# A change to a kernel

A Trainium2 kernel in Tile for eight cores. Each change is traced through the code before it is run; then its result is given, and at the end why.

## The inputs

From the reference program:

~~~python
D_MODEL = 1024
BATCH = 1
SEQ = 1024
DEPTH = 2
CTX_LEN = 256
GRID_W = 64
ROPE_BASE = 10000.0
Q_BLOCK = 128
RMS_EPS = 1e-6
LN_EPS = 1e-5
A_WIDTH = 512
A_KERNEL = 31
B_HEADS = 4
B_HEAD_DIM = 64
B_V_DIM = 2 * B_HEAD_DIM
B_QK_COLS = B_HEADS * 2 * B_HEAD_DIM
B_WIDTH = B_HEADS * B_V_DIM
AB_IN = 2 * A_WIDTH + 2 * B_QK_COLS + B_WIDTH
AB_OUT = A_WIDTH + B_WIDTH
C_HEADS = 16
C_NOPE = 64
C_ROPE = 32
C_V = 64
C_Q_RANK = 768
C_KV_RANK = 256
C_IN = C_Q_RANK + C_KV_RANK + C_ROPE
FFN_HIDDEN = 2816
FFN_KERNEL = 3
N_EVEN = (DEPTH + 1) // 2
N_ODD = DEPTH // 2
kernel_name = 'hybrid_conv_diffattn_mla_dit_trunk'
_drawn_inputs = setup_float32
def setup_float32(seed: int = 0) -> dict:
    key = jax.random.key(0)
    ks = iter(jax.random.split(key, 40))
    def nrm(shape, scale):
        return jax.random.normal(next(ks), shape, jnp.float32) * scale
    def gain(shape):
        return 1.0 + nrm(shape, 0.05)
    D = D_MODEL
    F = FFN_HIDDEN
    return {
        'x': nrm((BATCH, SEQ, D), 1.0),
        'c': nrm((BATCH, D), 1.0),
        'ctx': nrm((BATCH, CTX_LEN, D), 1.0),
        'c_ctx': nrm((D,), 1.0),
        'ada_w': nrm((DEPTH, D, 6 * D), 0.5 * D ** -0.5),
        'ada_b': nrm((DEPTH, 6 * D), 0.02),
        'norm_mix_pre': gain((DEPTH, D)),
        'norm_mix_post': gain((DEPTH, D)),
        'norm_ffn_pre': gain((DEPTH, D)),
        'norm_ffn_post': gain((DEPTH, D)),
        'ffn_w_up': nrm((DEPTH, D, 2 * F), D ** -0.5),
        'ffn_conv_w': nrm((DEPTH, FFN_KERNEL, F), FFN_KERNEL ** -0.5),
        'ffn_conv_b': nrm((DEPTH, F), 0.02),
        'ffn_w_down': nrm((DEPTH, F, D), F ** -0.5),
        'ab_w_in': nrm((N_EVEN, D, AB_IN), D ** -0.5),
        'a_conv_w': nrm((N_EVEN, A_KERNEL, A_WIDTH), A_KERNEL ** -0.5),
        'a_conv_b': nrm((N_EVEN, A_WIDTH), 0.02),
        'a_ln_g': gain((N_EVEN, A_WIDTH)),
        'a_ln_b': nrm((N_EVEN, A_WIDTH), 0.02),
        'b_lambda': nrm((N_EVEN, 4, B_HEAD_DIM), 0.1),
        'b_subln': gain((N_EVEN, B_V_DIM)),
        'ab_w_out': nrm((N_EVEN, AB_OUT, D), AB_OUT ** -0.5),
        'c_w_in': nrm((N_ODD, D, C_IN), D ** -0.5),
        'c_q_norm': gain((N_ODD, C_Q_RANK)),
        'c_kv_norm': gain((N_ODD, C_KV_RANK)),
        'c_w_uq': nrm((N_ODD, C_Q_RANK, C_HEADS * (C_NOPE + C_ROPE)), C_Q_RANK ** -0.5),
        'c_w_ukv': nrm((N_ODD, C_KV_RANK, C_HEADS * (C_NOPE + C_V)), C_KV_RANK ** -0.5),
        'c_w_out': nrm((N_ODD, C_HEADS * C_V, D), (C_HEADS * C_V) ** -0.5),
    }
def setup_float32(seed=0):
    import zlib
    import numpy as np
    out = dict(_drawn_inputs(seed))
    spreads = {}
    factors = {'norm_mix_pre': 3.671,
     'norm_ffn_post': 2.856,
     'ffn_conv_b': 7.992,
     'a_conv_b': 7.653,
     'a_ln_g': 5.226,
     'a_ln_b': 8.0,
     'b_lambda': 7.274,
     'b_subln': 3.791,
     'c_q_norm': 8.0,
     'c_kv_norm': 3.805}
    for name, (base, spread) in spreads.items():
        noise = np.random.default_rng([zlib.crc32(name.encode()), seed]).standard_normal(out[name].shape)
        drawn = base * np.exp(spread * noise) if base else spread * noise
        out[name] = jnp.asarray(drawn.astype(out[name].dtype))
    for name, factor in factors.items():
        out[name] = (out[name] * factor).astype(out[name].dtype)
    return out
def setup_inputs():
    return {k: jnp.asarray(v).astype(jnp.bfloat16) for k, v in setup_float32(0).items()}
~~~

## The kernel

This version passes the check below. Parts that the changes do not touch are left out, as marked.

~~~python
import numpy as np
import concourse.bass as bass
import concourse.tile as tile
# ... lines 4 to 9 stand in the diff
P = 128
GROUPS = [list(range(8))]
RMS_EPS = 1e-6
LN_EPS = 1e-5
LAMBDA_INIT = 0.2
def input_shard_spec():
    return {"ada_w": (None, None, ("core_a", "core_b", "hbm"))}
def rope_tables(dim, pos_rows, pos_cols):
    half = dim // 4
    inv = 10000.0 ** (-np.arange(half, dtype=np.float64) / half)
    ar = inv[:, None] * pos_rows[None, :]
    ac = inv[:, None] * pos_cols[None, :]
    ang = np.concatenate([ar, ar, ac, ac], axis=0)
    return np.cos(ang).astype(np.float32), np.sin(ang).astype(np.float32)
def rot_matrix(dim):
    half = dim // 4
    m = np.zeros((dim, dim), np.float32)
# ... lines 27 to 43 left out
    r0[64:, 64:] = rot_matrix(64)
    r1 = np.zeros((128, 32), np.float32)
    r1[64:96] = rot_matrix(32)
    cst = nc.inline_tensor(np.concatenate([np.eye(128, dtype=np.float32), r0, r1], 1), name="csts")
    em = np.ones((8, 2), np.float32)
    em[0, 0] = 0.0
    em[7, 1] = 0.0
    emt = nc.inline_tensor(em, name="edge_mask")
    from contextlib import ExitStack
    with ExitStack() as es:
        body(tc, nc, ins, out, pid, tab0, tab1, cst, emt, es)
def body(tc, nc, ins, out, pid, tab0, tab1, cst, emt, es):
    cp = es.enter_context(tc.sbuf_pool(name="cp", bufs=1))
    wp = es.enter_context(tc.sbuf_pool(name="wp", bufs=7))
    pp = es.enter_context(tc.psum_pool(name="pp", bufs=2))
    uid = [0]
    def nm(s):
# ... lines 61 to 71 stand in the diff
    def act(o, i, f, **k):
        nc.scalar.activation(o, i, f, **k)
    def coll(outt, send, pattern, key):
        with tc.collective(replica_groups=GROUPS, shared_outs=[outt], sems=1) as cc:
            (recv,) = cc.sems
            kw = {key: pattern}
            inc = cc.remote_dma_broadcast_einops(outt, send, remote_sem=recv, **kw)
            cc.wait_inc(recv, 16, acquire=[outt])
    cstf = cp.tile([P, 288], F32, name="cstf")
# ... lines 81 to 90 stand in the diff
    onesf = cp.tile([P, 128], F32, name="onesf")
    nc.vector.memset(onesf[:], 1.0)
    crow = cp.tile([16, 128], BF, name="crow")
    nc.scalar.dma_start(out=crow[0:8, :], in_=ins["c"][0, :].rearrange("(a b) -> a b", b=128))
    nc.scalar.dma_start(out=crow[8:16, :], in_=ins["c_ctx"][:].rearrange("(a b) -> a b", b=128))
    NV = 768
    ada_slots = []
    for l in range(2):
        pair = []
        for h in range(2):
            w = wslot()
            v = w[:, 0:4 * NV].rearrange("p (k n) -> p k n", n=NV)
            pair.append((w, v))
        ada_slots.append(pair)
    def load_ada(l):
        src = ins["ada_w"][l].rearrange("(h k p) n -> h p k n", p=128, h=2)
        for h in range(2):
            nc.sync.dma_start(out=ada_slots[l][h][1], in_=src[h])
    load_ada(0)
    vrow = cp.tile([P, 4, 128], BF, name="vrow")
    nc.vector.memset(vrow[:], 0.0)
    lrow = cp.tile([16, 64], BF, name="lrow")
# ... lines 113 to 123 left out
    vload("qn", 1, 77, ins["c_q_norm"][0].rearrange("(a b) -> a b", b=128), 6)
# ... lines 125 to 130 left out
    VOFF["acw"] = 128 + 86
# ... lines 132 to 135 left out
    edge = cp.tile([P, 2], F32, name="edge")
    nc.gpsimd.dma_start(out=edge[:], in_=emt[bass.ds(pid, 1), :].to_broadcast([P, 2]))
    pb_cm = tc.sbuf_pool(name="pb", bufs=1)
    pb = pb_cm.__enter__()
    pa_cm = tc.sbuf_pool(name="pa", bufs=1)
    pa = pa_cm.__enter__()
    win = pa.tile([P, 8, 384], BF, name="win")
    wsrc = ins["ab_w_in"][0].rearrange("(k p) n -> p k n", p=128)
    xt_tiles = []
    for i in range(10):
        t = pa.tile([P, 1024], BF, tag="xt", bufs=4, name=nm("xt"))
        src = ins["ctx"][0, i * 128:(i + 1) * 128, :] if i < 2 else ins["x"][0, (i - 2) * 128:(i - 1) * 128, :]
        nc.sync.dma_start(out=t[:], in_=src)
        xt_tiles.append(t)
# ... lines 150 to 153 left out
    rope = pa.tile([P, 2, 1024], F32, name="rope")
    nc.sync.dma_start(out=rope[:], in_=tab0[:])
    C0 = 166
    xres = cp.tile([P, 8, C0], F32, name="xres")
    xa = pa.tile([P, 1024], BF, name="xa")
    xb = pa.tile([38, 1024], BF, name="xb")
# ... lines 160 to 165 left out
    cT = cp.tile([P, 2, 8], BF, name="cT")
    pt = ps_t(BF)
    nc.tensor.transpose(pt[:, 0:16], crow[:, :], ident[0:16, 0:16])
    csig = cp.tile([P, 16], F32, name="csig")
    act(csig[:], pt[:, 0:16], ACTF.Sigmoid)
    nc.vector.tensor_tensor(cT[:].rearrange("p a b -> p (a b)"), pt[:, 0:16], csig[:], op=ALU.mult)
    vT = cp.tile([P, 512], F32, name="vT")
    pt = ps_t(BF)
    for t in range(4):
        nc.tensor.transpose(pt[:, t * 128:(t + 1) * 128], vrow[:, t, :], ident)
    nc.vector.tensor_copy(vT[:], pt[:, 0:512])
    lT = cp.tile([64, 16], F32, name="lT")
    pt = ps_t(BF)
    nc.tensor.transpose(pt[0:64, 0:16], lrow[:, :], ident[0:16, 0:16])
    nc.vector.tensor_copy(lT[:], pt[0:64, 0:16])
    def vcol(key, i=0, n=1):
        o = VOFF[key] + i
        return vT[:, o:o + n]
    mods = []
    def do_ada(l):
        ps = ps_o()
        for j in range(6):
            for k in range(8):
                nc.tensor.matmul(ps[:, 2 * j:2 * j + 2], lhsT=ada_slots[l][k // 4][1][:, k % 4, j * 128:(j + 1) * 128],
                                 rhs=cT[:, :, k], start=(k == 0), stop=(k == 7))
        send = cp.tile([P, 12], F32, name=f"adas{l}")
        nc.vector.tensor_copy(send[:], ps[:, 0:12])
        raw = cp.tile([P, 8, 12], F32, name=f"adar{l}")
        coll(raw[:], send[:], "R p f -> S p R f", "repeat")
        mod = cp.tile([P, 48, 2], F32, name=f"mod{l}")
        nc.vector.tensor_tensor(mod[:], raw[:].rearrange("p r (j v) -> p (r j) v", v=2),
                                vcol("ada_b", l * 48, 48).unsqueeze(2).to_broadcast([P, 48, 2]), op=ALU.add)
        d = {"mod": mod}
        for nme, m, g, plus in (("s1", 1, "mix_pre", 1.0), ("g1", 2, "mix_post", 0.0), ("s2", 4, "ffn_pre", 1.0), ("g2", 5, "ffn_post", 0.0)):
            t = cp.tile([P, 8, 2], F32, name=f"{nme}_{l}")
            nc.vector.scalar_tensor_tensor(t[:], mod[:, m * 8:m * 8 + 8, :], plus, vcol(g, l * 8, 8).unsqueeze(2).to_broadcast([P, 8, 2]),
                                           op0=ALU.add, op1=ALU.mult)
            d[nme] = t
        d["b1"] = mod[:, 0:8, :]
        d["b2"] = mod[:, 24:32, :]
# ... lines 206 to 212 stand in the diff
    nc.vector.memset(mhalf[:], -0.5)
    for i in range(10):
        xt = xt_tiles[i]
        junk = pa.tile([P, 1024], BF, tag="junk", bufs=2, name=nm("junk"))
        if i % 2 == 0:
            act(junk[:], xt[:], ACTF.Square, accum_out=ssq[:, i:i + 1])
        else:
            nc.vector.scalar_tensor_tensor(junk[:], xt[:], 1.0, xt[:], op0=ALU.mult, op1=ALU.mult, accum_out=ssq[:, i:i + 1])
        nc.vector.tensor_scalar(rst[:, i:i + 1], ssq[:, i:i + 1], 1.0 / 1024, RMS_EPS, op0=ALU.mult, op1=ALU.add)
        nc.gpsimd.tensor_tensor(rst[:, i:i + 1], rst[:, i:i + 1], mhalf[:, 0:1], op=ALU.pow)
        xn = pa.tile([P, 1024], BF, tag="xn", bufs=2, name=nm("xn"))
        nc.vector.tensor_scalar(xn[:], xt[:], rst[:, i:i + 1], None, op0=ALU.mult)
        pt = ps_t(BF)
        for k in range(8):
            nc.tensor.transpose(pt[:, k * 128:(k + 1) * 128], xn[:, k * 128:(k + 1) * 128], ident)
        dst = hxT[:, :, i * 128:(i + 1) * 128]
        srcp = pt[:].rearrange("p (k t) -> p k t", t=128)
        if i % 2 == 0:
# ... lines 231 to 239 stand in the diff
    for k in range(8):
        nc.vector.tensor_scalar(wc[:, k, :], win[:, k, :], M0["s1"][:, k, 1:2], None, op0=ALU.mult)
    pbias = ps_o()
    for ci, cs in enumerate((0, 256)):
# ... lines 244 to 250 stand in the diff
        for k in range(8):
            nc.tensor.matmul(pvb[:, v * 128:(v + 1) * 128], lhsT=b1b[:, k, v:v + 1].to_broadcast([P, 128]), rhs=win[:, k, 128:256],
                             start=(k == 0), stop=(k == 7))
    nc.vector.tensor_copy(vbias[:].rearrange("p a b -> p (a b)"), pvb[:, 0:256])
    pt = ps_t(BF)
    for k in range(8):
        nc.tensor.transpose(pt[:, k * 128:(k + 1) * 128], xa[:, k * 128:(k + 1) * 128], ident)
    nc.vector.tensor_copy(xres[:, :, 2:130], pt[:].rearrange("p (k t) -> p k t", t=128))
    pt = ps_t(BF)
    for k in range(8):
        nc.tensor.transpose(pt[:, k * 38:(k + 1) * 38], xb[:, k * 128:(k + 1) * 128], ident[0:38, 0:38])
    pv = pt[:, 0:304].rearrange("p (k t) -> p k t", t=38)
# ... lines 263 to 269 stand in the diff
        for k in range(8):
            nc.tensor.matmul(ps[:, 0:n], lhsT=w[:, k, 256:384], rhs=hxT[:, k, c0:c0 + n], start=(k == 0), stop=(k == 7))
        sg = pa.tile([64, 512], F32, tag="sg", bufs=2, name=nm("sg"))
        act(sg[:, 0:n], ps[64:128, 0:n], ACTF.Sigmoid, bias=qab[64:128, 1, v:v + 1])
        def glu(dst, a, b):
            nc.vector.scalar_tensor_tensor(dst, ps[0:64, a:b], qab[0:64, 1, v:v + 1], sg[:, a:b], op0=ALU.add, op1=ALU.mult)
        if c0 == 0:
            glu(u[0:64, 557:557 + 143], 0, 143)
            glu(u[64:128, 542:542 + 143], 113, 256)
        elif c0 == 256:
            glu(u[0:64, 15:527], 0, 512)
            glu(u[64:128, 0:15], 497, 512)
# ... lines 282 to 300 stand in the diff
            tb = pa.tile([P, 512], F32, tag="tb", bufs=2, name=nm("tb"))
            rc = rope[:, 0, c0 - 256:c0 - 256 + 512]
            rs = rope[:, 1, c0 - 256:c0 - 256 + 512]
            nc.gpsimd.tensor_tensor(ta[:], raw[:], rc, op=ALU.mult)
# ... lines 305 to 311 stand in the diff
        ps = ps_o()
        for k in range(8):
            nc.tensor.matmul(ps[:, 0:128], lhsT=hxT[:, k, i * 128:(i + 1) * 128], rhs=w[:, k, 128:256], start=(k == 0), stop=(k == 7))
        nc.vector.tensor_tensor(va[:, i, 0:128], ps[:, 0:128], vbias[:, v, :], op=ALU.add)
# ... lines 316 to 326 stand in the diff
    def conv_x():
        ps = ps_mm()
        for t in range(31):
            nc.tensor.matmul(ps[:], lhsT=diag[:, t, :], rhs=u[:, t:t + 512], start=(t == 0), stop=(t == 30))
        for h in range(2):
            act(usend[:, 4 * h:4 * h + 4, 2:130], ps[64 * h:64 * h + 64, :].rearrange("p (a b) -> p a b", b=128),
                ACTF.Identity, bias=acb[64 * h:64 * h + 64])
    def conv_c():
        ps = ps_mm()
        for t in range(31):
            nc.tensor.matmul(ps[:, 0:128], lhsT=diag[:, t, :], rhs=u[:, 542 + t:542 + t + 128], start=(t == 0), stop=(t == 30))
        for h in range(2):
            act(usend[:, 4 * h:4 * h + 4, 133:165], ps[64 * h:64 * h + 64, 0:128].rearrange("p (a b) -> p a b", b=32),
                ACTF.Identity, bias=acb[64 * h:64 * h + 64])
    def halos(t):
        nc.gpsimd.tensor_copy(t[:, 1:8, 0:2], t[:, 0:7, 128:130])
# ... lines 343 to 404 stand in the diff
        for a in range(0, kts, per):
            m = min(per, kts - a)
            w = wslot()
            v = w[:, 0:m * n].rearrange("p (k n) -> p k n", n=n)
            nc.sync.dma_start(out=v, in_=src[:, a:a + m, :])
            tiles.append(v)
        return lambda k: tiles[k // per][:, k % per, :]
    def load_up(l):
        src = ins["ffn_w_up"][l].rearrange("(k p) n -> p k n", p=128)
        ch = {}
        for c in range(6):
            n = 512 if c < 5 else 256
            for s in range(2):
                w = wslot()
                v = w[:, 0:8 * n].rearrange("p (k n) -> p k n", n=n)
                nc.sync.dma_start(out=v, in_=src[:, :, s * 2816 + c * 512:s * 2816 + c * 512 + n])
# ... lines 421 to 428 left out
    def rstd_from(pool, ps, C, inv_n, eps):
        r = pool.tile([P, C], F32, tag="rstd", bufs=2, name=nm("rstd"))
        nc.vector.tensor_scalar(r[:], ps, inv_n, eps, op0=ALU.mult, op1=ALU.add)
        act(r[:], r[:], ACTF.Ln)
        act(r[:], r[:], ACTF.Exp, scale=-0.5)
        return r
    def post_norm(pool, C, segs_, mm_emit, g, resid):
        yg = pool.tile([P, 8, C], F32, tag="yg", name=nm("yg"))
        sq = pool.tile([P, 8, C], BF, tag="sq", bufs=2, name=nm("sq"))
        st = ps_t()
        for m in range(8):
            ps = mm_emit(m)
            act(sq[:, m, :], ps, ACTF.Square)
# ... lines 442 to 447 left out
            e.tensor_tensor(yg[:, a:b, :], yg[:, a:b, :], r[:].unsqueeze(1).to_broadcast([P, b - a, C]), op=ALU.mult)
            e.tensor_tensor(resid[:, a:b, :], resid[:, a:b, :], yg[:, a:b, :], op=ALU.add)
    def pre_norm(pool, C, segs_, s, b_, resid, h):
        sq = pool.tile([P, 8, C], BF, tag="sq", bufs=2, name=nm("sq"))
        st = ps_t()
        for a, b in ((0, 3), (3, 5), (5, 8)):
            act(sq[:, a:b, :], resid[:, a:b, :], ACTF.Square)
        for m in range(8):
            nc.tensor.matmul(st[:, 0:C], lhsT=ones[:], rhs=sq[:, m, :], start=(m == 0), stop=(m == 7))
        r = rstd_from(pool, st[:, 0:C], C, 1.0 / 1024, RMS_EPS)
        t = pool.tile([P, 8, C], F32, tag="yg", name=nm("pn"))
        for a, b, e in ((0, 3, nc.vector), (3, 5, nc.gpsimd), (5, 8, nc.vector)):
            e.tensor_tensor(t[:, a:b, :], resid[:, a:b, :], r[:].unsqueeze(1).to_broadcast([P, b - a, C]), op=ALU.mult)
            for k in range(a, b):
                for c, d, v in segs_:
                    nc.vector.tensor_scalar(h[:, k, c:d], t[:, k, c:d], s[:, k, v:v + 1], b_[:, k, v:v + 1], op0=ALU.mult, op1=ALU.add)
# ... lines 464 to 470 stand in the diff
            gt = ps[:, 256:256 + C]
            a = pool.tile([P, C - 2], F32, tag="cva", bufs=3, name=nm("cva"))
            act(a[:], gt[:, 1:C - 1], ACTF.Identity, scale=vcol(cw, 22 + j), bias=vcol("cb", cb + j))
            nc.vector.scalar_tensor_tensor(a[:], gt[:, 0:C - 2], vcol(cw, j), a[:], op0=ALU.mult, op1=ALU.add)
# ... lines 475 to 481 stand in the diff
    for r in range(8):
        nc.tensor.matmul(stm[0:64, 0:C0], lhsT=ones[0:64, 0:64], rhs=urecv[:, r, :], start=(r == 0), stop=(r == 7))
    for r in range(8):
        nc.tensor.matmul(stm[0:64, 256:256 + C0], lhsT=ones[0:64, 0:64], rhs=usq[:, r, :], start=(r == 0), stop=(r == 7))
    mu = pm.tile([64, C0], F32, name="mu")
    nc.vector.tensor_scalar(mu[:], stm[0:64, 0:C0], 1.0 / 512, None, op0=ALU.mult)
    var = pm.tile([64, C0], F32, name="var")
    nc.vector.tensor_tensor(var[:], mu[:], mu[:], op=ALU.mult)
    nc.vector.scalar_tensor_tensor(var[:], stm[0:64, 256:256 + C0], 1.0 / 512, var[:], op0=ALU.mult, op1=ALU.subtract)
    nc.vector.tensor_scalar(var[:], var[:], 0.0, LN_EPS, op0=ALU.max, op1=ALU.add)
    act(var[:], var[:], ACTF.Ln)
    act(var[:], var[:], ACTF.Exp, scale=-0.5)
    un = pm.tile([64, 8, C0], F32, name="un")
    nc.vector.tensor_tensor(un[:], urecv[:], mu[:].unsqueeze(1).to_broadcast([64, 8, C0]), op=ALU.subtract)
    nc.vector.tensor_tensor(un[:], un[:], var[:].unsqueeze(1).to_broadcast([64, 8, C0]), op=ALU.mult)
    for r in range(8):
        act(yaT[64 * (r % 2):64 * (r % 2) + 64, r // 2, :], un[:, r, :], ACTF.Silu, scale=lT[:, r:r + 1], bias=lT[:, 8 + r:9 + r])
    lamt = cp.tile([P, 4, 64], BF, name="lamt")
    nc.gpsimd.dma_start(out=lamt[:], in_=ins["b_lambda"][:, :, :].to_broadcast([P, 4, 64]))
    lamp = cp.tile([P, 2, 64], F32, name="lamp")
    nc.vector.tensor_tensor(lamp[:], lamt[:, 0:4:2, :], lamt[:, 1:4:2, :], op=ALU.mult)
    lams = cp.tile([P, 2], F32, name="lams")
    nc.vector.tensor_reduce(lams[:], lamp[:], axis=AX.X, op=ALU.add)
    act(lams[:], lams[:], ACTF.Exp)
    nlam = cp.tile([P, 1], F32, name="nlam")
    nc.vector.tensor_tensor(nlam[:], lams[:, 1:2], lams[:, 0:1], op=ALU.subtract)
    nc.vector.tensor_scalar(nlam[:], nlam[:], -LAMBDA_INIT, None, op0=ALU.add)
    sub8 = cp.tile([P, 1], F32, name="sub8")
    nc.vector.tensor_scalar(sub8[:], vcol("subln"), 1.0 - LAMBDA_INIT, None, op0=ALU.mult)
    yd = pm.tile([P, 4, C0], F32, name="yd")
    nc.vector.scalar_tensor_tensor(yd[:], orecv[:, 1:8:2, :], nlam[:], orecv[:, 0:8:2, :], op0=ALU.mult, op1=ALU.add)
    ydq = pm.tile([P, 4, C0], BF, name="ydq")
    act(ydq[:], yd[:], ACTF.Square)
    rs = pm.tile([P, 4, C0], F32, name="rs")
    for hh in range(2):
        st = ps_t()
        nc.tensor.matmul(st[:, 0:2 * C0], lhsT=ones[:], rhs=ydq[:, 2 * hh:2 * hh + 2, :].rearrange("p a b -> p (a b)"), start=True, stop=True)
# ... lines 519 to 525 stand in the diff
        ps = ps_o()
        for k in range(8):
            rhs = yaT[:, k, :] if k < 4 else ybT[:, k - 4, :]
            nc.tensor.matmul(ps[:, 0:C0], lhsT=wo0(k)[:, m * 128:(m + 1) * 128], rhs=rhs, start=(k == 0), stop=(k == 7))
        return ps[:, 0:C0]
# ... lines 531 to 537 stand in the diff
        nc.vector.tensor_scalar(t[:, :, e1[0]:e1[1]], t[:, :, e1[0]:e1[1]], edge[:, 1:2], None, op0=ALU.mult)
    mask(h0, (0, 2), (130, 132))
    mask(h0, (132, 133), (165, 166))
    pm_cm.__exit__(None, None, None)
    pb_cm.__exit__(None, None, None)
    p2_cm = tc.sbuf_pool(name="p2", bufs=1)
    p2 = p2_cm.__enter__()
    G0 = C0 - 2
    hid0 = p2.tile([P, 22, G0], BF, name="hid0")
    ffn_up(p2, 0, C0, h0, hid0, up0)
    dn0 = load_down(0)
    def mm_dn0(m):
        ps = ps_o()
        for k in range(22):
            nc.tensor.matmul(ps[:, 0:G0], lhsT=dn0(k)[:, m * 128:(m + 1) * 128], rhs=hid0[:, k, :], start=(k == 0), stop=(k == 21))
        return ps[:, 0:G0]
# ... lines 554 to 560 stand in the diff
    wq = load_rows(ins["c_w_uq"][0].rearrange("(k p) n -> p k n", p=128), 6, 1536, 2)
    wkv = p2.tile([P, 2, 2, 128], BF, name="wkv")
    kvsrc = ins["c_w_ukv"][0].rearrange("(k p) n -> p k n", p=128)
    for h in range(2):
        for c in range(2):
            nc.sync.dma_start(out=wkv[:, :, c, h * 64:(h + 1) * 64], in_=kvsrc[:, :, bass.ds(pid * 256 + (h * 128 + c * 64), 64)])
    wo1 = load_rows(ins["c_w_out"][0].rearrange("(k p) n -> p k n", p=128), 8, 1024, 4)
    rp1 = p2.tile([P, 2, 128], F32, name="rp1")
    nc.sync.dma_start(out=rp1[64:96, :, :], in_=tab1[bass.ds(pid, 1), :, :, :].rearrange("a p c t -> (a p) c t"))
    cosb, sinb = rp1[64:96, 0, :], rp1[64:96, 1, :]
    latp = p2.tile([P, 2, 160], F32, name="latp")
    latq = p2.tile([P, 2, 160], BF, name="latq")
    for j in range(2):
        ps = ps_mm()
        for k in range(8):
            nc.tensor.matmul(ps[:, 0:G0], lhsT=ci_w(k)[:, 768 + j * 128:768 + (j + 1) * 128], rhs=h1[:, k, :], start=(k == 0), stop=(k == 7))
        nc.vector.tensor_copy(latp[:, j, 0:128], ps[:, XS])
        nc.vector.tensor_copy(latp[:, j, 128:160], ps[:, CS])
    act(latq[:], latp[:], ACTF.Square)
    st = ps_t()
# ... lines 581 to 594 stand in the diff
    nc.vector.tensor_copy(kps[64:96, 128:160], ps[64:96, CS])
    nc.vector.tensor_copy(kraw[64:96, :], ps[64:96, XS])
    pr = ps_mm()
    nc.tensor.matmul(pr[64:96, 0:128], lhsT=rot1, rhs=kraw[64:96, :], start=True, stop=True)
    kta = p2.tile([P, 128], F32, name="kta")
    ktb = p2.tile([P, 128], F32, name="ktb")
# ... lines 601 to 607 stand in the diff
    cqp = p2.tile([P, 6, 128], F32, name="cqp")
    cqq = p2.tile([P, 6, 128], BF, name="cqq")
    st = ps_t()
    for j in range(6):
        ps = ps_mm()
        for k in range(8):
            nc.tensor.matmul(ps[:, 0:128], lhsT=ci_w(k)[:, j * 128:(j + 1) * 128], rhs=h1[:, k, XS], start=(k == 0), stop=(k == 7))
        nc.vector.tensor_copy(cqp[:, j, :], ps[:, 0:128])
        act(cqq[:, j, :], ps[:, 0:128], ACTF.Square)
# ... lines 617 to 626 stand in the diff
            hd = 4 * g + hh
            for k in range(6):
                nc.tensor.matmul(ps[0:96, hh * 128:(hh + 1) * 128], lhsT=wq(k)[:, hd * 96:(hd + 1) * 96], rhs=cq[:, k, :], start=(k == 0), stop=(k == 5))
# ... lines 630 to 636 stand in the diff
        qa = p2.tile([P, 4, 128], F32, tag="qa", bufs=2, name=nm("qa"))
        qb = p2.tile([P, 4, 128], F32, tag="qb", bufs=2, name=nm("qb"))
# ... lines 639 to 645 stand in the diff
    for c0, r0, rn in ((0, 0, 3), (480, 3, 3), (960, 6, 2)):
        ps = ps_mm()
        n = rn * 160
        for j in range(2):
            wk = wkv[:, j, 0, :]
# ... lines 651 to 659 stand in the diff
        for j in range(2):
# ... lines 661 to 694 stand in the diff
        ps = ps_o()
        for k in range(8):
            nc.tensor.matmul(ps[:, 0:C1], lhsT=wo1(k)[:, m * 128:(m + 1) * 128], rhs=o1[:, k, :], start=(k == 0), stop=(k == 7))
        return ps[:, 0:C1]
    x1 = xres[:, :, 1:131]
# ... lines 700 to 706 stand in the diff
    p3 = es.enter_context(tc.sbuf_pool(name="p3", bufs=1))
    xtok = p3.tile([P, 1024], F32, name="xtok")
    grow = p3.tile([P, 1024], F32, name="grow")
    hid1 = p3.tile([P, 22, 128], BF, name="hid1")
    ffn_up(p3, 1, C1, h2, hid1, up1)
    dn1 = load_down(1)
    for q in range(2):
        pt = ps_t()
        for k in range(4):
            nc.tensor.transpose(pt[:, k * 128:(k + 1) * 128], xres[:, 4 * q + k, 2:130], identf)
        nc.vector.tensor_copy(xtok[:, q * 512:(q + 1) * 512], pt[:])
        pt = ps_t()
        for k in range(4):
            dg = p3.tile([P, 128], F32, tag="dg", bufs=2, name=nm("dg"))
            nc.vector.tensor_scalar(dg[:], identf, M1["g2"][:, 4 * q + k, 0:1], None, op0=ALU.mult)
            nc.tensor.matmul(pt[:, k * 128:(k + 1) * 128], lhsT=onesf[:], rhs=dg[:], start=True, stop=True)
        nc.vector.tensor_copy(grow[:, q * 512:(q + 1) * 512], pt[:])
    act(dum[0:1, 1:2], onesf[0:1, 0:1], ACTF.Ln)
    ys = []
    fs = p3.tile([P, 2], F32, name="fs")
    for q in range(2):
        ps = ps_o()
        for k in range(22):
            nc.tensor.matmul(ps[:], lhsT=hid1[:, k, :], rhs=dn1(k)[:, q * 512:(q + 1) * 512], start=(k == 0), stop=(k == 21))
        junk = p3.tile([P, 512], BF, tag="fj", bufs=2, name=nm("fj"))
        act(junk[:], ps[:], ACTF.Square, accum_out=fs[:, q:q + 1])
        ys.append(ps)
# ... lines 734 to 736 left out
    act(fr[:], fr[:], ACTF.Ln)
    act(fr[:], fr[:], ACTF.Exp, scale=-0.5)
    fin = p3.tile([P, 1024], BF, name="fin")
    for q in range(2):
        sl = slice(q * 512, (q + 1) * 512)
        t = p3.tile([P, 512], F32, tag="ft", bufs=2, name=nm("ft"))
# ... lines 743 to 747 left out
~~~

## The check

Each version is built for the chip and then run in the instruction-level simulator with its race detector on. The run must end, and the outputs must be finite and agree with the reference within bounds. A version can fail by a data race, a semaphore race, a deadlock, NaN or inf, wrong values, a read of memory that it has not written, or a refusal by the build. The simulator fills memory that was never written with NaN and refuses most reads of bytes that still belong to an earlier tile. Tile gives a tile its slot at its first write; tiles of one tag take their slots in the order in which the code first writes them, while other ready work may be reordered; a deadlock over slots is found when the kernel is built.

## Change 1, to the kernel above

~~~diff
--- before.py
+++ after.py
@@ -4,6 +4,7 @@
 from concourse import mybir
 BF = mybir.dt.bfloat16
 F32 = mybir.dt.float32
+HF = mybir.dt.float16
 ACTF = mybir.ActivationFunctionType
 ALU = mybir.AluOpType
 AX = mybir.AxisListType
@@ -61,11 +62,13 @@
         uid[0] += 1
         return f"{s}_{uid[0]}"
     def ps_mm():
-        return pp.tile([P, 512], F32, tag="mm", bufs=4, name=nm("mm"))
+        return pp.tile([P, 512], F32, tag="mm", bufs=3, name=nm("mm"))
+    def ps_mx():
+        return pp.tile([P, 512], F32, tag="mx", bufs=2, name=nm("mx"))
     def ps_o():
         return pp.tile([P, 512], F32, tag="o", bufs=2, name=nm("o"))
     def ps_t(dt=F32):
-        return pp.tile([P, 512] if dt == F32 else [P, 1024], dt, tag="t", bufs=2, name=nm("t"))
+        return pp.tile([P, 512] if dt == F32 else [P, 1024], dt, tag="t", bufs=1, name=nm("t"))
     WS = 4224
     def wslot():
         return wp.tile([P, WS], BF, tag="w", name=nm("w"))
@@ -81,10 +84,13 @@
     nc.scalar.dma_start(out=cstf[:], in_=cst[:])
     cstb = cp.tile([P, 288], BF, name="cstb")
     nc.vector.tensor_copy(cstb[:], cstf[:])
+    cst16 = cp.tile([P, 288], HF, name="cst16")
+    nc.vector.tensor_copy(cst16[:], cstf[:])
     ident = cstb[:, 0:128]
+    ident16 = cst16[:, 0:128]
     identf = cstf[:, 0:128]
-    rot0 = cstb[:, 128:256]
-    rot1 = cstb[64:96, 256:288]
+    rot0 = cst16[:, 128:256]
+    rot1 = cst16[64:96, 256:288]
     ones = cp.tile([P, 128], BF, name="ones")
     nc.vector.memset(ones[:], 1.0)
     dum = cp.tile([1, 2], F32, name="dum")
@@ -206,7 +212,7 @@
         mods.append(d)
     do_ada(0)
     M0 = mods[0]
-    hxT = pa.tile([P, 8, 1280], BF, name="hxT")
+    hxT = pa.tile([P, 8, 1280], HF, name="hxT")
     ssq = pa.tile([P, 10], F32, name="ssq")
     rst = pa.tile([P, 10], F32, name="rst")
     mhalf = cp.tile([P, 10], F32, name="mhalf")
@@ -231,9 +237,9 @@
             nc.vector.tensor_copy(dst, srcp)
         else:
             act(dst, srcp, ACTF.Copy)
-    wx = pa.tile([P, 8, 384], BF, name="wx")
-    wc = pa.tile([P, 8, 384], BF, name="wc")
-    b1b = pa.tile([P, 8, 2], BF, name="b1b")
+    wx = pa.tile([P, 8, 384], HF, name="wx")
+    wc = pa.tile([P, 8, 384], HF, name="wc")
+    b1b = pa.tile([P, 8, 2], HF, name="b1b")
     nc.vector.tensor_copy(b1b[:], M0["b1"])
     for k in range(8):
         nc.vector.tensor_scalar(wx[:, k, :], win[:, k, :], M0["s1"][:, k, 0:1], None, op0=ALU.mult)
@@ -244,7 +250,11 @@
         for k in range(8):
             nc.tensor.matmul(pbias[:, ci * 2:ci * 2 + 2], lhsT=win[:, k, cs:cs + 128], rhs=b1b[:, k, :], start=(k == 0), stop=(k == 7))
     qab = pb.tile([P, 2, 2], F32, name="qab")
-    nc.vector.tensor_copy(qab[:].rearrange("p a b -> p (a b)"), pbias[:, 0:4])
+    qsc = pb.tile([P, 1], F32, name="qsc")
+    nc.vector.memset(qsc[0:64], 0.125)
+    nc.vector.memset(qsc[64:128], 1.0)
+    nc.vector.tensor_scalar(qab[:, 0, :], pbias[:, 0:2], qsc[:], None, op0=ALU.mult)
+    nc.vector.tensor_copy(qab[:, 1, :], pbias[:, 2:4])
     vbias = pa.tile([P, 2, 128], F32, name="vbias")
     pvb = ps_o()
     for v in range(2):
@@ -263,7 +273,7 @@
     nc.vector.tensor_copy(xres[:, :, 0:2], pv[:, :, 0:2])
     nc.vector.tensor_copy(xres[:, :, 130:166], pv[:, :, 2:38])
     segs = [(0, 256, wc, 1), (256, 512, wx, 0), (768, 512, wx, 0)]
-    u = pb.tile([P, 700], BF, name="u")
+    u = pb.tile([P, 700], HF, name="u")
     nc.gpsimd.memset(u[:], 0.0)
     for c0, n, w, v in segs:
         ps = ps_mm()
@@ -282,19 +292,19 @@
         else:
             glu(u[64:128, 15:527], 0, 512)
             glu(u[0:64, 527:542], 0, 15)
-    qT = pb.tile([65, 1280], BF, name="qT")
-    kT = pb.tile([65, 1280], BF, name="kT")
+    qT = pb.tile([65, 1280], HF, name="qT")
+    kT = pb.tile([65, 1280], HF, name="kT")
     nc.gpsimd.memset(kT[64:65, :], 1.0)
     for c0, n, w, v in segs:
         ps = ps_mm()
         for k in range(8):
             nc.tensor.matmul(ps[:, 0:n], lhsT=w[:, k, 0:128], rhs=hxT[:, k, c0:c0 + n], start=(k == 0), stop=(k == 7))
         if v == 1:
-            act(qT[0:64, c0:c0 + n], ps[0:64, 0:n], ACTF.Identity, bias=qab[0:64, 0, v:v + 1])
+            act(qT[0:64, c0:c0 + n], ps[0:64, 0:n], ACTF.Identity, scale=0.125, bias=qab[0:64, 0, v:v + 1])
             act(kT[0:64, c0:c0 + n], ps[64:128, 0:n], ACTF.Identity, bias=qab[64:128, 0, v:v + 1])
         else:
-            raw = pa.tile([P, 512], BF, tag="raw", bufs=2, name=nm("raw"))
-            act(raw[:], ps[:], ACTF.Identity, bias=qab[:, 0, v:v + 1])
+            raw = pa.tile([P, 512], HF, tag="raw", bufs=2, name=nm("raw"))
+            act(raw[:], ps[:], ACTF.Identity, scale=qsc[:], bias=qab[:, 0, v:v + 1])
             pr = ps_mm()
             nc.tensor.matmul(pr[:], lhsT=rot0, rhs=raw[:], start=True, stop=True)
             ta = pa.tile([P, 512], F32, tag="ta", bufs=2, name=nm("ta"))
@@ -305,7 +315,7 @@
             nc.vector.tensor_tensor(tb[:], pr[:], rs, op=ALU.mult)
             nc.vector.tensor_tensor(qT[0:64, c0:c0 + n], ta[0:64, :], tb[0:64, :], op=ALU.add)
             nc.vector.tensor_tensor(kT[0:64, c0:c0 + n], ta[64:128, :], tb[64:128, :], op=ALU.add)
-    va = pb.tile([P, 10, 129], BF, name="va")
+    va = pb.tile([P, 10, 129], HF, name="va")
     nc.gpsimd.memset(va[:, :, 128:129], 1.0)
     for i in range(10):
         w, v = (wc, 1) if i < 2 else (wx, 0)
@@ -316,11 +326,11 @@
     pa_cm.__exit__(None, None, None)
     pm_cm = tc.sbuf_pool(name="pm", bufs=1, reuse_waits="tile")
     pm = pm_cm.__enter__()
-    diag = pb.tile([P, 31, 128], BF, name="diag")
+    diag = pb.tile([P, 31, 128], HF, name="diag")
     for t in range(31):
-        nc.gpsimd.tensor_scalar(diag[:, t, :], ident, vcol("acw", t), 1.0, op0=ALU.mult, op1=ALU.mult)
-    usend = pb.tile([64, 8, C0], BF, name="usend")
-    osend = pb.tile([P, 8, C0], BF, name="osend")
+        nc.gpsimd.tensor_scalar(diag[:, t, :], ident16, vcol("acw", t), 1.0, op0=ALU.mult, op1=ALU.mult)
+    usend = pb.tile([64, 8, C0], HF, name="usend")
+    osend = pb.tile([P, 8, C0], HF, name="osend")
     nc.gpsimd.memset(usend[:], 0.0)
     nc.gpsimd.memset(osend[:], 0.0)
     acb = vcol("acb")
@@ -343,62 +353,78 @@
         nc.gpsimd.tensor_copy(t[:, 0:7, 130:132], t[:, 1:8, 2:4])
         nc.gpsimd.tensor_copy(t[:, 1:8, 132:133], t[:, 0:7, 164:165])
         nc.gpsimd.tensor_copy(t[:, 0:7, 165:166], t[:, 1:8, 133:134])
-    def row_max_block(pool, qsl, ksl, krows, qt_n, chunks, qcol0, dst_row):
-        pmx = pool.tile([P, 4, 3], F32, tag="pm", bufs=2, name=nm("pm"))
-        nmx = pool.tile([P, 4], BF, tag="nmx", bufs=2, name=nm("nmx"))
+    def interleave(*gens):
+        gens = [g for g in gens if g is not None]
+        while gens:
+            for g in list(gens):
+                if next(g, 1) == 1:
+                    gens.remove(g)
+    def g_rowmax(pool, qsl, ksl, krows, qt_n, chunks, qcol0, dst_row):
+        nch = len(chunks)
         for qi in range(qt_n):
+            pmx = pool.tile([P, 3], F32, tag="pm", bufs=4, name=nm("pm"))
+            nmx = pool.tile([P, 1], HF, tag="nmx", bufs=4, name=nm("nmx"))
             for ci, (k0, kn) in enumerate(chunks):
-                ps = ps_mm()
+                ps = ps_mx()
                 nc.tensor.matmul(ps[:, 0:kn], lhsT=qsl[0:krows, qcol0 + qi * 128:qcol0 + (qi + 1) * 128],
                                  rhs=ksl[0:krows, k0:k0 + kn], start=True, stop=True)
-                nc.vector.reduce_max(pmx[:, qi, ci:ci + 1], ps[:, 0:kn], axis=AX.X)
-        nch = len(chunks)
-        nc.vector.tensor_reduce(nmx[:, 0:qt_n], pmx[:, 0:qt_n, 0:nch], axis=AX.X, op=ALU.max, negate=True)
-        pr = ps_t()
-        rp = 96 if krows == 96 else 64
-        for qi in range(qt_n):
-            nc.tensor.matmul(pr[rp:rp + 1, qi * 128:(qi + 1) * 128], lhsT=nmx[:, qi:qi + 1], rhs=ident, start=True, stop=True)
+                nc.vector.reduce_max(pmx[:, ci:ci + 1], ps[:, 0:kn], axis=AX.X)
+                yield 0
+            nc.vector.tensor_reduce(nmx[:], pmx[:, 0:nch], axis=AX.X, op=ALU.max, negate=True)
+            if qi == 0:
+                pr = ps_t()
+            rp = 96 if krows == 96 else 64
+            nc.tensor.matmul(pr[rp:rp + 1, qi * 128:(qi + 1) * 128], lhsT=nmx[:], rhs=ident16, start=True, stop=True)
         nc.vector.tensor_copy(dst_row, pr[rp:rp + 1, 0:qt_n * 128])
-    def blk0(qcol0, qt_n, kts):
+        yield 0
+    CH = [(0, 512), (512, 512), (1024, 256)]
+    def g_exp0(eT, qcol0, qt_n, kts):
         nq = qt_n * 128
-        chunks = [(0, 512), (512, 512), (1024, 256)] if kts == 10 else [(0, 256)]
-        row_max_block(pb, qT, kT, 64, qt_n, chunks, qcol0, qT[64:65, qcol0:qcol0 + nq])
-        eT = pb.tile([P, 10, 512], BF, tag="eT", bufs=2, name=nm("eT"))
         for kt in range(kts):
             ps = ps_mm()
             nc.tensor.matmul(ps[:, 0:nq], lhsT=kT[:, kt * 128:(kt + 1) * 128], rhs=qT[:, qcol0:qcol0 + nq], start=True, stop=True)
-            act(eT[:, kt, 0:nq], ps[:, 0:nq], ACTF.Exp, scale=0.125)
-        return eT
-    def pv0(eT, qcol0, qt_n, kts):
+            act(eT[:, kt, 0:nq], ps[:, 0:nq], ACTF.Exp)
+            yield 0
+    def rm0(qcol0, qt_n, kts):
+        return g_rowmax(pb, qT, kT, 64, qt_n, CH if kts == 10 else [(0, 256)], qcol0, qT[64:65, qcol0:qcol0 + qt_n * 128])
+    def g_pv0(eT, qcol0, qt_n, kts):
         for qi in range(qt_n):
             po = ps_o()
             for kt in range(kts):
                 nc.tensor.matmul(po[:, 0:129], lhsT=eT[:, kt, qi * 128:(qi + 1) * 128], rhs=va[:, kt, :], start=(kt == 0), stop=(kt == kts - 1))
+                if kt % 4 == 3:
+                    yield 0
             rz = pb.tile([P, 1], F32, tag="rz", bufs=3, name=nm("rz"))
             nc.vector.reciprocal(rz[:], po[:, 128:129])
-            on = pb.tile([P, 128], BF, tag="on", bufs=3, name=nm("on"))
+            on = pb.tile([P, 128], HF, tag="on", bufs=3, name=nm("on"))
             nc.vector.tensor_scalar(on[:], po[:, 0:128], rz[:], None, op0=ALU.mult)
-            pt = ps_t(BF)
-            nc.tensor.transpose(pt[:, 0:128], on[:], ident)
+            yield 0
+            pt = ps_o()
+            nc.tensor.matmul(pt[:, 0:128], lhsT=on[:], rhs=ident16, start=True, stop=True)
             tt = qcol0 // 128 + qi
             if tt < 2:
                 nc.vector.tensor_copy(osend[:, 4 * tt:4 * tt + 4, 133:165], pt[:, 0:128].rearrange("p (a b) -> p a b", b=32))
             else:
                 nc.vector.tensor_copy(osend[:, tt - 2, 2:130], pt[:, 0:128])
+            yield 0
+    def g_conv():
+        conv_c()
+        yield 0
+        conv_x()
+        halos(usend)
+        yield 0
     act(dum[0:1, 1:2], onesf[0:1, 0:1], ACTF.Ln)
-    e1 = blk0(256, 4, 10)
-    conv_c()
-    conv_x()
-    halos(usend)
-    urecv = pb.tile([64, 8, C0], BF, name="urecv")
+    eTs = [pb.tile([P, 10, 512], HF, tag="eT", bufs=2, name=nm("eT")) for _ in range(2)]
+    eTc = pb.tile([P, 2, 256], HF, name="eTc")
+    interleave(rm0(256, 4, 10))
+    interleave(g_exp0(eTs[0], 256, 4, 10), rm0(768, 4, 10))
+    interleave(g_conv())
+    urecv = pb.tile([64, 8, C0], HF, name="urecv")
     coll(urecv[:], usend[:], "R p S f -> S p R f", "rearrange")
-    e2 = blk0(768, 4, 10)
-    pv0(e1, 256, 4, 10)
-    e3 = blk0(0, 2, 2)
-    pv0(e2, 768, 4, 10)
-    pv0(e3, 0, 2, 2)
+    interleave(g_exp0(eTs[1], 768, 4, 10), rm0(0, 2, 2), g_pv0(eTs[0], 256, 4, 10))
+    interleave(g_exp0(eTc, 0, 2, 2), g_pv0(eTs[1], 768, 4, 10), g_pv0(eTc, 0, 2, 2))
     halos(osend)
-    orecv = pb.tile([P, 8, C0], BF, name="orecv")
+    orecv = pb.tile([P, 8, C0], HF, name="orecv")
     coll(orecv[:], osend[:], "R p S f -> S p R f", "rearrange")
     def load_rows(src, kts, n, per):
         tiles = []
@@ -464,7 +490,7 @@
     def ffn_up(pool, l, C, h, g_out, up):
         cw, cb = f"cw{l}", l * 22
         for j in range(22):
-            ps = ps_mm()
+            ps = ps_mm() if j % 5 in (0, 2, 4) else ps_mx()
             for s in (1, 0):
                 for k in range(8):
                     nc.tensor.matmul(ps[:, s * 256:s * 256 + C], lhsT=up(s, j, k), rhs=h[:, k, :], start=(k == 0), stop=(k == 7))
@@ -475,7 +501,7 @@
             nc.vector.scalar_tensor_tensor(a[:], gt[:, 2:C], vcol(cw, 44 + j), a[:], op0=ALU.mult, op1=ALU.add)
             act(a[:], a[:], ACTF.Silu)
             nc.vector.tensor_tensor(g_out[:, j, :], ps[:, 1:C - 1], a[:], op=ALU.mult)
-    yaT = pm.tile([P, 4, C0], BF, name="yaT")
+    yaT = pm.tile([P, 4, C0], HF, name="yaT")
     usq = pm.tile([64, 8, C0], BF, name="usq")
     act(usq[:], urecv[:], ACTF.Square)
     stm = ps_t()
@@ -519,7 +545,7 @@
         nc.vector.tensor_scalar(rs[:, 2 * hh:2 * hh + 2, :].rearrange("p a b -> p (a b)"), st[:, 0:2 * C0], 1.0 / 128, RMS_EPS, op0=ALU.mult, op1=ALU.add)
     act(rs[:], rs[:], ACTF.Ln)
     act(rs[:], rs[:], ACTF.Exp, scale=-0.5)
-    ybT = pm.tile([P, 4, C0], BF, name="ybT")
+    ybT = pm.tile([P, 4, C0], HF, name="ybT")
     nc.vector.scalar_tensor_tensor(ybT[:], yd[:], sub8[:], rs[:], op0=ALU.mult, op1=ALU.mult)
     SEG0 = [(0, 132, 0), (132, 166, 1)]
     def mm_out0(m):
@@ -531,7 +557,7 @@
     fp_cm = None
     post_norm(pm, C0, SEG0, mm_out0, M0["g1"], xres)
     up0 = load_up(0)
-    h0 = cp.tile([P, 8, C0], BF, name="h0")
+    h0 = cp.tile([P, 8, C0], HF, name="h0")
     pre_norm(pm, C0, SEG0, M0["s2"], M0["b2"], xres, h0)
     def mask(t, e0, e1):
         nc.vector.tensor_scalar(t[:, :, e0[0]:e0[1]], t[:, :, e0[0]:e0[1]], edge[:, 0:1], None, op0=ALU.mult)
@@ -554,7 +580,7 @@
     SEGG = [(0, 132, 0), (132, 164, 1)]
     act(dum[0:1, 1:2], onesf[0:1, 0:1], ACTF.Ln)
     post_norm(p2, G0, SEGG, mm_dn0, M0["g2"], xres[:, :, 1:165])
-    h1 = p2.tile([P, 8, G0], BF, name="h1")
+    h1 = p2.tile([P, 8, G0], HF, name="h1")
     pre_norm(p2, G0, SEGG, M1["s1"], M1["b1"], xres[:, :, 1:165], h1)
     XS, CS = slice(1, 129), slice(132, 164)
     ci_w = load_rows(ins["c_w_in"][0].rearrange("(k p) n -> p k n", p=128), 8, 1056, 4)
@@ -581,14 +607,14 @@
     for j in range(2):
         nc.tensor.matmul(st[:, 0:160], lhsT=ones[:], rhs=latq[:, j, :], start=(j == 0), stop=(j == 1))
     rk = rstd_from(p2, st[:, 0:160], 160, 1.0 / 256, RMS_EPS)
-    lats = p2.tile([P, 2, 160], BF, name="lats")
+    lats = p2.tile([P, 2, 160], HF, name="lats")
     for j in range(2):
         nc.vector.scalar_tensor_tensor(lats[:, j, :], latp[:, j, :], vcol("kvn", j), rk[:], op0=ALU.mult, op1=ALU.mult)
-    lat = p2.tile([P, 8, 320], BF, name="lat")
+    lat = p2.tile([P, 8, 320], HF, name="lat")
     coll(lat[:], lats[:].rearrange("p j t -> p (j t)"), "R p f -> S p R f", "repeat")
     latv = lat[:].rearrange("p r (j t) -> p j r t", j=2)
-    kps = p2.tile([P, 160], BF, name="kps")
-    kraw = p2.tile([P, 128], BF, name="kraw")
+    kps = p2.tile([P, 160], HF, name="kps")
+    kraw = p2.tile([P, 128], HF, name="kraw")
     ps = ps_mm()
     for k in range(8):
         nc.tensor.matmul(ps[64:96, 0:G0], lhsT=ci_w(k)[:, 1024:1056], rhs=h1[:, k, :], start=(k == 0), stop=(k == 7))
@@ -601,7 +627,7 @@
     nc.vector.tensor_tensor(kta[64:96, :], ps[64:96, XS], cosb, op=ALU.mult)
     nc.vector.tensor_tensor(ktb[64:96, :], pr[64:96, 0:128], sinb, op=ALU.mult)
     nc.vector.tensor_tensor(kps[64:96, 0:128], kta[64:96, :], ktb[64:96, :], op=ALU.add)
-    kk = [p2.tile([P, 1280], BF, name=f"kk{i}") for i in range(2)]
+    kk = [p2.tile([P, 1280], HF, name=f"kk{i}") for i in range(2)]
     kpe_dst = kk[0][64:96, :].rearrange("p (r t) -> p r t", r=8)
     coll(kpe_dst, kps[64:96, :], "R p f -> S p R f", "repeat")
     nc.vector.tensor_copy(kk[1][64:96, :], kk[0][64:96, :])
@@ -617,10 +643,12 @@
     for j in range(6):
         nc.tensor.matmul(st[:, 0:128], lhsT=ones[:], rhs=cqq[:, j, :], start=(j == 0), stop=(j == 5))
     rq = rstd_from(p2, st[:, 0:128], 128, 1.0 / 768, RMS_EPS)
-    cq = p2.tile([P, 6, 128], BF, name="cq")
+    cq = p2.tile([P, 6, 128], HF, name="cq")
+    qn8 = p2.tile([P, 6], F32, name="qn8")
+    nc.vector.tensor_scalar(qn8[:], vcol("qn", 0, 6), 0.125, None, op0=ALU.mult)
     for j in range(6):
-        nc.vector.scalar_tensor_tensor(cq[:, j, :], cqp[:, j, :], vcol("qn", j), rq[:], op0=ALU.mult, op1=ALU.mult)
-    qsend = p2.tile([96, 8, 2, 128], BF, name="qsend")
+        nc.vector.scalar_tensor_tensor(cq[:, j, :], cqp[:, j, :], qn8[:, j:j + 1], rq[:], op0=ALU.mult, op1=ALU.mult)
+    qsend = p2.tile([96, 8, 2, 128], HF, name="qsend")
     for g in range(4):
         ps = ps_mm()
         for hh in range(4):
@@ -630,7 +658,7 @@
         psv = ps[:].rearrange("p (h t) -> p h t", t=128)
         qv = qsend[:, 2 * g:2 * g + 2, :, :].rearrange("p s h t -> p (s h) t")
         act(qv[0:64], psv[0:64], ACTF.Copy)
-        qraw = p2.tile([P, 4, 128], BF, tag="qraw", bufs=2, name=nm("qraw"))
+        qraw = p2.tile([P, 4, 128], HF, tag="qraw", bufs=2, name=nm("qraw"))
         act(qraw[64:96], psv[64:96], ACTF.Copy)
         pr = ps_mm()
         nc.tensor.matmul(pr[64:96, :], lhsT=rot1, rhs=qraw[64:96].rearrange("p h t -> p (h t)"), start=True, stop=True)
@@ -639,7 +667,7 @@
         nc.vector.tensor_tensor(qa[64:96], psv[64:96], cosb.unsqueeze(1).to_broadcast([32, 4, 128]), op=ALU.mult)
         nc.vector.tensor_tensor(qb[64:96], pr[64:96, :].rearrange("p (h t) -> p h t", t=128), sinb.unsqueeze(1).to_broadcast([32, 4, 128]), op=ALU.mult)
         nc.vector.tensor_tensor(qv[64:96], qa[64:96], qb[64:96], op=ALU.add)
-    qq = p2.tile([P, 2, 1024], BF, name="qq")
+    qq = p2.tile([P, 2, 1024], HF, name="qq")
     coll(qq[0:96].rearrange("p h (r t) -> p h r t", t=128), qsend[:], "R p S h t -> S p h R t", "rearrange")
     for i in range(2):
         nc.gpsimd.memset(kk[i][96:97, :], 1.0)
@@ -651,9 +679,9 @@
             nc.tensor.matmul(ps[:, 0:n], lhsT=wk, rhs=latv[:, j, r0:r0 + rn, :], start=(j == 0), stop=(j == 1))
         act(kk[0][0:64, c0:c0 + n], ps[0:64, 0:n], ACTF.Copy)
         nc.vector.tensor_copy(kk[1][0:64, c0:c0 + n], ps[64:128, 0:n])
-    v1 = p2.tile([P, 10, 2, 65], BF, name="v1")
+    v1 = p2.tile([P, 10, 2, 65], HF, name="v1")
     nc.gpsimd.memset(v1[:, :, :, 64:65], 1.0)
-    latf = p2.tile([P, 2, 1280], BF, name="latf")
+    latf = p2.tile([P, 2, 1280], HF, name="latf")
     nc.gpsimd.tensor_copy(latf[:].rearrange("p j (r t) -> p j r t", r=8), latv)
     for kt in range(10):
         ps = ps_o()
@@ -661,34 +689,51 @@
             wv = wkv[:, j, 1, :]
             nc.tensor.matmul(ps[:, 0:128], lhsT=latf[:, j, kt * 128:(kt + 1) * 128], rhs=wv, start=(j == 0), stop=(j == 1))
         nc.vector.tensor_copy(v1[:, kt, :, 0:64], ps[:, 0:128].rearrange("p (h c) -> p h c", c=64))
-    SC1 = 96.0 ** -0.5
-    o1send = p2.tile([P, 8, 130], BF, name="o1send")
+    SC1 = 8.0 * 96.0 ** -0.5
+    o1send = p2.tile([P, 8, 130], HF, name="o1send")
     nc.gpsimd.memset(o1send[:, 0:1, 0:1], 0.0)
     nc.gpsimd.memset(o1send[:, 7:8, 129:130], 0.0)
-    on1 = p2.tile([P, 8, 128], BF, name="on1")
-    for i, b in ((0, 0), (1, 0), (0, 1), (1, 1)):
-        qT1 = qq[:, i, :]
-        row_max_block(p2, qT1, kk[i], 96, 4, [(0, 512), (512, 512), (1024, 256)], b * 512, qq[96:97, i, b * 512:(b + 1) * 512])
-        eT = p2.tile([P, 10, 512], BF, tag="eT1", bufs=2, name=nm("eT1"))
+    on1 = p2.tile([P, 8, 128], HF, name="on1")
+    def rm1(i, b):
+        return g_rowmax(p2, qq[:, i, :], kk[i], 96, 4, CH, b * 512, qq[96:97, i, b * 512:(b + 1) * 512])
+    def g_exp1(eT, i, b):
         for kt in range(10):
             ps = ps_mm()
             nc.tensor.matmul(ps[:], lhsT=kk[i][0:97, kt * 128:(kt + 1) * 128], rhs=qq[0:97, i, b * 512:(b + 1) * 512], start=True, stop=True)
             act(eT[:, kt, :], ps[:], ACTF.Exp, scale=SC1)
+            yield 0
+    def g_pv1(eT, i, b):
         for qi in range(4):
             po = ps_o()
             for kt in range(10):
                 nc.tensor.matmul(po[:, 0:65], lhsT=eT[:, kt, qi * 128:(qi + 1) * 128], rhs=v1[:, kt, i, :], start=(kt == 0), stop=(kt == 9))
+                if kt % 4 == 3:
+                    yield 0
             rz = p2.tile([P, 1], F32, tag="rz1", bufs=3, name=nm("rz1"))
             nc.vector.reciprocal(rz[:], po[:, 64:65])
             t = b * 4 + qi
             nc.vector.tensor_scalar(on1[:, t, i * 64:(i + 1) * 64], po[:, 0:64], rz[:], None, op0=ALU.mult)
+            yield 0
             if i == 1:
-                pt = ps_t(BF)
-                nc.tensor.transpose(pt[:, 0:128], on1[:, t, :], ident)
+                pt = ps_o()
+                nc.tensor.matmul(pt[:, 0:128], lhsT=on1[:, t, :], rhs=ident16, start=True, stop=True)
                 nc.vector.tensor_copy(o1send[:, t, 1:129], pt[:, 0:128])
+                yield 0
+    blocks = [(0, 0), (1, 0), (0, 1), (1, 1)]
+    eTq = {}
+    for step in range(6):
+        gens = []
+        if 1 <= step <= 4:
+            eTq[step - 1] = p2.tile([P, 10, 512], HF, tag="eT1", bufs=2, name=nm("eT1"))
+            gens.append(g_exp1(eTq[step - 1], *blocks[step - 1]))
+        if step <= 3:
+            gens.append(rm1(*blocks[step]))
+        if step >= 2:
+            gens.append(g_pv1(eTq[step - 2], *blocks[step - 2]))
+        interleave(*gens)
     nc.gpsimd.tensor_copy(o1send[:, 1:8, 0:1], o1send[:, 0:7, 128:129])
     nc.gpsimd.tensor_copy(o1send[:, 0:7, 129:130], o1send[:, 1:8, 1:2])
-    o1 = p2.tile([P, 8, 130], BF, name="o1")
+    o1 = p2.tile([P, 8, 130], HF, name="o1")
     coll(o1[:], o1send[:], "R p S f -> S p R f", "rearrange")
     C1 = 130
     def mm_out1(m):
@@ -700,7 +745,7 @@
     SEG1 = [(0, C1, 0)]
     post_norm(p2, C1, SEG1, mm_out1, M1["g1"], x1)
     up1 = load_up(1)
-    h2 = cp.tile([P, 8, C1], BF, name="h2")
+    h2 = cp.tile([P, 8, C1], HF, name="h2")
     pre_norm(p2, C1, SEG1, M1["s2"], M1["b2"], x1, h2)
     mask(h2, (0, 1), (129, 130))
     p2_cm.__exit__(None, None, None)
~~~

### Trace

1. The hunks, in order.
- `HF` float16 is added.
- PSUM tags: `mm` goes 4→3, new `mx` gets 2, `o` stays 2, `t` goes 2→1.
- `cst16` and `ident16` are new; `rot0` and `rot1` now come from `cst16`.
- `hxT`, `wx`, `wc`, `b1b`, `u`, `qT`, `kT`, `raw`, `va`, `diag`, `usend`, `osend` become HF.
- `qsc` scales the query half by 0.125 in `qab`, in the v==1 activation and in `raw`.
- `row_max_block`, `blk0` and `pv0` become generators driven by `interleave`; `eTs` and `eTc` are allocated up front; the output transpose becomes a matmul into `ps_o()`.
- `ffn_up` alternates `mm` and `mx`.
- `yaT`, `ybT`, `h0`, `h1`, `h2`, `lats`, `lat`, `kps`, `kraw`, `kk`, `cq`, `qsend`, `qraw`, `qq`, `v1`, `latf`, `o1send`, `on1`, `o1` become HF.
- `qn8` and `SC1 = 8.0 * 96.0 ** -0.5` rescale layer 1. Its attention becomes a six-step pipeline.

2. PSUM total. A `[P, 512]` F32 tile is 2048 bytes, one bank; the BF form `[P, 1024]` is also 2048 bytes. 3+2+2+1 = 8 banks, and the Trainium skill's PSUM page gives 8 per partition. The space is full but fits.

3. Does any place hold two `t` tiles at once, now that only one slot exists? `g_rowmax` takes `pr = ps_t()` at qi==0 and holds it until the copy to `dst_row`. During that span the other generators use `ps_mm` and `ps_o`; `conv_x` uses `ps_mm`. No interleave call holds two `rm0` or two `rm1`. `post_norm` holds `st` while the printed `mm_emit` functions take `ps_o`. The two `ys` tiles near the end are `ps_o`. The printed lines never overlap two `t` tiles.

4. Constants. `cst16` is filled by `nc.vector.tensor_copy(cst16[:], cstf[:])` before any use. `rot0` meets `raw` HF, `rot1` meets `kraw` and `qraw` HF. `ident` stays BF where `xn`, `xa`, `xb` BF are transposed into BF `pt`. Matmuls that pair a BF weight with an HF operand (`win` with `b1b`, `wkv` with `lat`, `up` with `h`) appear; the Trainium skill does not say whether fp16 and bf16 may mix. None of the pages shows a refusal, so this stays a small residual risk.

5. Scaling of block B. `qab[:, 0, :]` is the bias times `qsc` (0.125 on partitions 0-63, 1.0 on 64-127). The v==1 query is 0.125·ps + 0.125·bias, and the key at 64:128 is unscaled. `raw` uses `scale=qsc[:]`, and rotation is linear. The row maximum is taken on scaled scores, row 64 of `kT` is 1.0, and Exp drops its 0.125. The algebra agrees.

6. Scaling of layer 1. `cq` carries 0.125, so scores and row maxima do too; `SC1` multiplies by 8. Agreement again. fp16 range: queries and keys are of order units to tens, scores of order tens to hundreds, exponentials near at most 1; 65504 is not approached.

7. First interleaves. `interleave(rm0(256, 4, 10))` finishes row 64 for columns 256:768. The next pairs `g_exp0(eTs[0], 256, 4, 10)` with `rm0(768, 4, 10)`: the row it reads is already written, and the other generator writes 768:1280. The third pairs `g_exp0(eTs[1], 768, ...)`, whose row is done, with `rm0(0, 2, 2)` and `g_pv0(eTs[0], ...)`, whose ten slices were all written in the second call. Each reader here follows a finished writer.

8. Fourth interleave: `interleave(g_exp0(eTc, 0, 2, 2), g_pv0(eTs[1], 768, 4, 10), g_pv0(eTc, 0, 2, 2))`. Here the producer and consumer of `eTc` sit in one call. Is each slice written before it is read? Round 1 by hand:
- `g_exp0`, kt=0: matmul, then `act(eTc[:, 0, 0:256], ...)`, then `yield 0`.
- `g_pv0(eTs[1])`, qi=0: kt 0 to 3, yield at `kt % 4 == 3`.
- `g_pv0(eTc)`, qi=0, kts=2: kt=0 reads `eTc[:, 0, 0:128]`, written. `0 % 4 == 3` is false, so no yield. kt=1 reads `lhsT=eT[:, kt, ...]` = `eTc[:, 1, 0:128]`. Again no yield. Then `rz`, `on`, yield.
- Round 2: `g_exp0`, kt=1: `act(eTc[:, 1, 0:256], ...)`.
So the traced program reads slice 1 one round before its only write.

9. Does anything else write `eTc[:, 1, :]` earlier, or reorder the pair? `eTc = pb.tile([P, 2, 256], HF, name="eTc")` is allocated with no memset, and its only writer is `g_exp0`. Tile tracks dependencies in the order traced: the later write becomes a write-after-read against the matmul, so the write is held behind the read. It cannot be moved ahead, and no race results. The matmul for the context queries, key tile 1, takes bytes that no instruction has written under this tile. They hold either NaN or an earlier tile's data. This is independent of schedule.

10. Could a deadlock at build come before it? In the same call two generators share `o` with two slots. Round 1: `po` of `eTs[1]` takes one and stays open until kt=9; `po` of `eTc` takes the other and ends with `on`. Round 2: `pt = ps_o()` of the `eTc` generator is the third tile. Slots come from a free pool, and the second tile's slot is free after `rz` and `on`. Round 3 finishes the first `po`, and its own `pt` follows. With slots taken from a free pool the order progresses; strict rotation would make the third tile wait on the first, whose last matmuls are traced later, which leaves a smaller doubt.

11. Layer 1 pipeline. Step s runs exp for block s-1, row max for block s, PV for block s-2. Step 1: exp(0) after rm1(0) of step 0. Step 2: PV(0) after exp(0) complete. Step 3: `eTq[2]` is the third `eT1` tile in two slots; its first exp waits for PV(0), which ended in step 2. Step 5: PV(3) alone. Producer and consumer are always in separate calls, unlike step 8. `on1[:, t, :]` is transposed only when i==1, after block (0,b) filled columns 0:64.

12. `ffn_up` with j%5 in (0,2,4) on `mm`, else `mx`: one tile per j, used and released within its trip. `qn8` and `qsc` are written before use. These close.

13. Weighing. The certain fault is the read of `eTc[:, 1, 0:128]` ahead of its write. The forecast is a refusal for a read of unwritten memory; the same bytes appearing as NaN is the nearest alternative, then a slot deadlock over `o`, then a refusal of mixed operand types.

Verdict before the run: it reads memory that it has not written, or goes out of bounds (chance of passing: 4 in 100).

### Result

The version read memory that it had not written, or went out of bounds.

~~~text
concourse.bass_interp.WorkerFailure: Worker process crashed during simulation: 1 (exit code 1), 2 (exit code 1), 3 (exit code 1), 4 (exit code 1), 5 (exit code 1), 6 (exit code 1), 7 (exit code 1), 8 (exit code 1)
Worker 1 raised RuntimeError: Attempt to read data for sbuf tensor eTc_765 (id: 94) accessed memory that's uninitialized
(The other workers' errors are in this exception's `raised`, and on stderr.)
~~~

## Trying a fix

Steps 8 and 9 already found it: Worker 1's uninitialized SBUF tensor `eTc_765` (id 94) is `eTc`, whose slice `kt=1` the PV generator reads a round early. The repair tried here traces both `eTc` exponentials before that generator starts; the other printed interleaves already finish their producers first.

~~~diff
--- before.py
+++ after.py
@@ -423,5 +423,6 @@
     coll(urecv[:], usend[:], "R p S f -> S p R f", "rearrange")
     interleave(g_exp0(eTs[1], 768, 4, 10), rm0(0, 2, 2), g_pv0(eTs[0], 256, 4, 10))
-    interleave(g_exp0(eTc, 0, 2, 2), g_pv0(eTs[1], 768, 4, 10), g_pv0(eTc, 0, 2, 2))
+    interleave(g_exp0(eTc, 0, 2, 2), g_pv0(eTs[1], 768, 4, 10))
+    interleave(g_pv0(eTc, 0, 2, 2))
     halos(osend)
     orecv = pb.tile([P, 8, C0], HF, name="orecv")
~~~

`g_exp0` writes both slices of `eTc` in the first call, so the second call reads only written bytes. No tile or byte is added, PSUM stays at 8 banks, and only one generator at a time now draws on tag `o`, which also removes the doubt of step 10. What remains is a hidden later fault: values after the move to float16, or the layer 1 pipeline, whose producers finish in earlier calls. That risk looks small. Chance of passing: 88 in 100.

The patched version passed the check.

The run confirms that tracing both `eTc` writes before the context PV generator is enough in the simulator; the patched version was not run on a chip. It cures the fault. It gives up only the interleaving of `g_pv0(eTc, 0, 2, 2)` with `g_exp0` on `eTc` and `g_pv0(eTs[1], 768, 4, 10)`; the float16 tiles, the generators and the other calls stay. The printed code shows no other place to mend.

## Why change 1 failed

Tile takes dependencies from the order in which the code issues instructions, so a write issued after a read can only wait for it and cannot supply it. Before the change, `blk0(0, 2, 2)` was a plain call that returned `e3` with both slices that `pv0(e3, 0, 2, 2)` reads written before it began.

A chip would be harmed: the code's order makes the first 128 context rows (`qi` 0) use leftover bytes as exponentials for key tile 1 (not run).

The trace in hindsight. The forecast was right. Step 8 decided it, with step 9 closing other writers and reordering.

Steps 7 and 8 miscount the calls: they pass over `interleave(g_conv())`, which is the third, so the call that step 7 names third is the fourth and the failing call is the fifth. Step 1 credits `qsc` with the scaling in the v==1 activation, which uses the literal `scale=0.125`. Neither slip touches the verdict.

The result settles two doubts: no build refusal over bf16 paired with fp16 (step 4) and no build deadlock over `o` in that call (step 10) appeared, since the failure arose in simulation. The patched version keeps the mixed operands and passes. Step 3 speaks only for printed lines.

To carry over. When straight-line stages become generators advanced in rounds, walk the rounds with the real loop counts for any producer and consumer placed in the same call, and see that the consumer never reads past what the producer has written by then. Here a yield conditioned on `kt % 4 == 3` never fires in two trips, so the consumer reads two slices in a round in which the producer writes one; with ten trips it would read four.
